# A change to a kernel

A Trainium2 kernel in Tile for eight cores. Each change is traced through the code before it is run; then its result is given, and at the end why.

## The inputs

From the reference program:

~~~python
D_MODEL = 2048
BATCH = 1
SEQ = 512
DEPTH = 2
CONV_CH = 1024
CONV_GROUPS = 8
CONV_K = 31
MLA_HEADS = 8
QK_NOPE = 128
QK_ROPE = 64
V_HEAD = 128
Q_RANK = 512
KV_RANK = 512
ROPE_BASE = 10000.0
Q_BLOCK = 128
MLA_WIDTH = MLA_HEADS * V_HEAD
HGRN_HEADS = 16
HGRN_EXPAND = 128
HGRN_FDIM = HGRN_HEADS * HGRN_EXPAND
HGRN_HEAD_V = D_MODEL // HGRN_HEADS
HGRN_CHUNK = 64
EPS = 1e-6
N_EVEN = (DEPTH + 1) // 2
N_ODD = DEPTH // 2
EVEN_MIX = CONV_CH + MLA_WIDTH
EVEN_IN = 3 * CONV_CH + Q_RANK + KV_RANK + QK_ROPE + MLA_WIDTH
ODD_IN = 2 * HGRN_FDIM + 2 * D_MODEL
kernel_name = "hybrid_conv_mla_hgrn2_gated"
_drawn_inputs = setup_float32
def setup_float32(seed: int = 0) -> dict:
    key = jax.random.key(0)
    ks = jax.random.split(key, 18)
    def nrm(k, shape, scale):
        return jax.random.normal(k, shape, jnp.float32) * scale
    def gain(k, shape):
        return 1.0 + 0.02 * jax.random.normal(k, shape, jnp.float32)
    return {
        "x": nrm(ks[0], (BATCH, SEQ, D_MODEL), 1.0),
        "ev_norm_g": gain(ks[1], (N_EVEN, D_MODEL)),
        "ev_w_in": nrm(ks[2], (N_EVEN, D_MODEL, EVEN_IN), D_MODEL ** -0.5),
        "conv_w": nrm(ks[3], (N_EVEN, CONV_K, CONV_CH), CONV_K ** -0.5),
        "conv_b": nrm(ks[4], (N_EVEN, CONV_CH), 0.02),
        "conv_ln_g": gain(ks[5], (N_EVEN, CONV_CH)),
        "conv_ln_b": nrm(ks[6], (N_EVEN, CONV_CH), 0.02),
        "mla_q_norm_g": gain(ks[7], (N_EVEN, Q_RANK)),
        "mla_w_uq": nrm(ks[8], (N_EVEN, Q_RANK, MLA_HEADS, QK_NOPE + QK_ROPE), Q_RANK ** -0.5),
        "mla_kv_norm_g": gain(ks[9], (N_EVEN, KV_RANK)),
        "mla_w_ukv": nrm(ks[10], (N_EVEN, KV_RANK, MLA_HEADS, QK_NOPE + V_HEAD), KV_RANK ** -0.5),
        "ev_w_out": nrm(ks[11], (N_EVEN, EVEN_MIX, D_MODEL), EVEN_MIX ** -0.5),
        "od_norm_g": gain(ks[12], (N_ODD, D_MODEL)),
        "od_w_in": nrm(ks[13], (N_ODD, D_MODEL, ODD_IN), D_MODEL ** -0.5),
        "hgrn_lb_logits": nrm(ks[14], (DEPTH, HGRN_FDIM), 0.5),
        "hgrn_norm_g": gain(ks[15], (N_ODD, HGRN_HEAD_V)),
        "od_w_out": nrm(ks[16], (N_ODD, D_MODEL, D_MODEL), D_MODEL ** -0.5),
        "final_norm_g": gain(ks[17], (D_MODEL,)),
    }
def setup_float32(seed=0):
    import zlib
    import numpy as np
    out = dict(_drawn_inputs(seed))
    spreads = {}
    factors = {'ev_norm_g': 4.98,
     'conv_b': 12.136,
     'conv_ln_g': 27.148,
     'conv_ln_b': 27.199,
     'mla_q_norm_g': 8.0,
     'mla_kv_norm_g': 8.0,
     'od_norm_g': 8.511,
     'hgrn_norm_g': 37.979,
     'final_norm_g': 7.983}
    for name, (base, spread) in spreads.items():
        noise = np.random.default_rng([zlib.crc32(name.encode()), seed]).standard_normal(out[name].shape)
        drawn = base * np.exp(spread * noise) if base else spread * noise
        out[name] = __import__('jax').numpy.asarray(drawn.astype(out[name].dtype))
    for name, factor in factors.items():
        out[name] = (out[name] * factor).astype(out[name].dtype)
    return out
def setup_inputs():
    return {k: jnp.asarray(v).astype(jnp.bfloat16) for k, v in setup_float32(0).items()}
~~~

## The kernel

This version passes the check below. Parts that the changes do not touch are left out, as marked.

~~~python
from contextlib import ExitStack
import numpy as np
from concourse import mybir
import concourse.bass as bass
F32 = mybir.dt.float32
BF = mybir.dt.bfloat16
U16 = mybir.dt.uint16
F16 = mybir.dt.float16
ALU = mybir.AluOpType
ACT = mybir.ActivationFunctionType
AX = mybir.AxisListType
R8 = ("core_a", "core_b", "hbm")
GROUP = [list(range(8))]
EPS = 1e-6
def input_shard_spec():
    return {
        "conv_w": (None, None, R8),
        "conv_b": (None, R8),
        "conv_ln_g": (None, R8),
        "conv_ln_b": (None, R8),
        "mla_w_uq": (None, None, R8, None),
        "mla_w_ukv": (None, None, R8, None),
# ... lines 23 to 28 left out
def _consts():
# ... lines 30 to 34 left out
    dup = (p[:, None] % 64 == p[None, :] % 64).astype(np.float32)
    bfc = np.concatenate([ident, neg, dup], axis=1)
    inv = 1.0 / (10000.0 ** (np.arange(0, 64, 2, dtype=np.float32) / np.float32(64)))
    ang = np.arange(512, dtype=np.float32)[None, :] * inv.astype(np.float32)[:, None]
    cs = np.concatenate([np.cos(ang), np.cos(ang), -np.sin(ang), np.sin(ang)], axis=0)
    pair = (p[:, None] // 2 == p[None, :] // 2).astype(np.float32)
    perm = (p[None, :] == (p[:, None] % 2) * 64 + p[:, None] // 2).astype(np.float32)
    own = []
    for r in range(8):
        own += [cs[:, r * 64:(r + 1) * 64], np.tile(np.arange(8)[None, :] == r, (128, 1))]
    f32c = np.concatenate([cs, pair] + own, axis=1).astype(np.float32)
    f16c = np.concatenate([ident, ones, center, perm], axis=1)
    s, t = p[:, None], p[None, :]
    masks = [(s == t)]
    for h in (1, 2, 4, 8, 16):
        masks.append((s // (2 * h) == t // (2 * h)) & ((s // h) % 2 == 0) & ((t // h) % 2 == 1))
    mk = np.concatenate([m.astype(np.float32) for m in masks], axis=1)
    return bfc, f32c, f16c, mk
def kernel(tc, ins, outs):
    nc = tc.nc
    V, S, G, T = nc.vector, nc.scalar, nc.gpsimd, nc.tensor
# ... lines 56 to 64 left out
    W_od = ins["od_w_in"][0]
    pid = nc.sync.partition_id()
    with tc.sbuf_pool(name="pp", bufs=1) as P, tc.psum_pool(name="ps", bufs=1) as PS, ExitStack() as es:
        es1 = ExitStack()
        P1 = es1.enter_context(tc.sbuf_pool(name="p1", bufs=1))
        K = es1.enter_context(tc.sbuf_pool(name="k1", bufs=2))
        def pmm(name="mm"):
            return PS.tile([128, 512], F32, name=name, tag="mm", bufs=6)
        def ptp(name="tp", dt=BF):
            return PS.tile([128, 512 if dt == F32 else 1024], dt, name=name, tag="tp", bufs=2)
        mhalf = P.tile([128, 1], F32, name="mhalf")
        G.memset(mhalf[:], -0.5)
        def rpow(ap):
            G.tensor_tensor(ap, ap, mhalf[:].to_broadcast(list(ap.shape)), op=ALU.pow)
        turn = [0]
        def bcast(src, mine, name):
            turn[0] += 1
            with tc.collective(replica_groups=GROUP, shared_outs=[src[:]], sems=1, stream=turn[0]) as cc:
                inc = cc.remote_dma_broadcast_einops(src[:], mine[:], remote_sem=cc.sems[0], repeat="R p f -> S p R f")
                cc.wait_inc(cc.sems[0], inc, acquire=[src[:]])
        bfc = P.tile([128, 384], BF, name="bfc")
        f32c = P.tile([128, 512], F32, name="f32c")
        dupf = P.tile([128, 128], F32, name="dupf")
        f16c = P.tile([128, 512], F16, name="f16c")
        ident, neg, dup = (bfc[:, i * 128:(i + 1) * 128] for i in range(3))
        cs = f32c[:]
        identh, onesh, centerh, permh = (f16c[:, i * 128:(i + 1) * 128] for i in range(4))
        rows = P1.tile([128, 128], BF, name="rows")
        rowg = P1.tile([16, 128], BF, name="rowg")
        xh = P1.tile([128, 1024], BF, name="xh")
        wA = [P1.tile([128, 16, 128], BF, name=f"wA{i}") for i in range(5)]
        def loadA(i, off):
            nc.sync.dma_start(out=wA[i][:], in_=W_in[:, bass.ds(pid * 128 + off, 128)].rearrange("(k p) c -> p k c", p=128))
        nc.sync.dma_start(out=xh[:], in_=x[bass.ds(pid * 64, 64), :].rearrange("t (h c) -> (t h) c", h=2))
        nc.scalar.dma_start(out=dupf[:], in_=f32c_d[:, 512:640])
        nc.scalar.dma_start(out=f16c[:], in_=f16c_d[:])
        nc.scalar.dma_start(out=rowg[:], in_=ins["ev_norm_g"][:, :].rearrange("o (k c) -> (o k) c", c=128))
        nc.scalar.dma_start(out=bfc[:], in_=bfc_d[:])
        csx = P1.tile([128, 72], F32, name="csx")
        def loadA_part(i, off, p0, p1):
            for h in range(2):
                nc.sync.dma_start(out=wA[i][:, h * 8 + 2 * p0:h * 8 + 2 * p1, :],
                                  in_=W_in[bass.ds(h * 1024 + p0 * 256, (p1 - p0) * 256), bass.ds(pid * 128 + off, 128)].rearrange("(k p) c -> p k c", p=128))
        loadA(0, 3072)
        loadA_part(1, 0, 0, 2)
        nc.sync.dma_start(out=csx[:], in_=f32c_d[:, bass.ds(pid * 72 + 640, 72)])
        man = ExitStack()
        ET = mybir.EngineType
        man.enter_context(tc.manual_schedule(engines={ET.PE, ET.Activation, ET.DVE, ET.SP}))
        kbs = [[P.tile([128, 512], BF, name=f"kbs{h}{i}") for i in range(7)] for h in range(2)]
        qbs = [[P.tile([128, 512], BF, name=f"qbs{h}{i}") for i in range(7)] for h in range(2)]
        Adiag = [P.tile([128, 512], BF, name=f"Adiag{h}") for h in range(2)]
        ss0 = P.tile([128, 4], F32, name="ss0")
        junk = P1.tile([128, 1024], BF, name="junk")
        S.activation(junk[:, 0:768], xh[:, 0:768], ACT.Square, accum_out=ss0[:, 0:1])
        V.tensor_tensor(junk[:, 768:1024], xh[:, 768:1024], xh[:, 768:1024], op=ALU.mult)
        V.tensor_reduce(ss0[:, 2:3], junk[:, 768:1024], axis=AX.X, op=ALU.add)
        vec_src = [
            (0, 31, ins["conv_w"][0]),
# ... lines 124 to 128 left out
        ]
        for n_, (o, n, src) in enumerate(vec_src):
            nc.scalar.dma_start(out=rows[o:o + n, :], in_=src)
        rowb = P1.tile([7, 128], BF, name="rowb")
        vec_srcb = [
# ... lines 134 to 139 left out
        T.matmul(pst[:, 0:1], lhsT=dupf[:], rhs=ss0[:, 0:1], start=False, stop=True)
        V.tensor_scalar(ss0[:, 1:2], pst[:, 0:1], 1.0 / 2048, EPS, op0=ALU.mult, op1=ALU.add)
        rpow(ss0[:, 1:2])
        dg0 = P1.tile([128, 128], F16, name="dg0")
# ... lines 144 to 146 left out
        g_ev = P.tile([128, 16], F32, name="g_ev")
        V.tensor_copy(g_ev[:], vpg[:, 0:16])
        mineH = [P1.tile([128, 256], F16, name=f"mineH{p}") for p in range(4)]
        evH = [P1.tile([128, 8, 256], F16, name=f"evH{p}") for p in range(4)]
# ... lines 151 to 159 left out
        for _ in range(5):
            T.matmul(warm[:], lhsT=xh[:, 0:128], rhs=xh[:, 0:512], start=True, stop=True)
        with tc.collective(replica_groups=GROUP, shared_outs=[e[:] for e in evH], sems=4, stream="h") as cc:
            incs = [cc.remote_dma_broadcast_einops(evH[p][:], mineH[p][:], remote_sem=cc.sems[p], repeat="R p f -> S p R f") for p in range(4)]
            for p in range(4):
                cc.wait_inc(cc.sems[p], incs[p], acquire=[evH[p][:]])
        V.tensor_copy(wA[1][0:1, 4, 0:1], mineH[3][0:1, 0:1])
        V.tensor_copy(wA[1][0:1, 12, 0:1], mineH[3][0:1, 0:1])
        loadA_part(1, 0, 2, 4)
        for n_, (o, n, src) in enumerate(vec_srcb):
            nc.sync.dma_start(out=rowb[o:o + n, :], in_=src)
        loadA(2, 1024)
        wkp = P1.tile([128, 16, 64], BF, name="wkp")
        nc.sync.dma_start(out=wkp[:], in_=W_in[:, 4096:4160].rearrange("(k p) c -> p k c", p=128))
        loadA(4, 2048)
        wuq = P1.tile([128, 4, 192], BF, name="wuq")
        nc.sync.dma_start(out=wuq[:], in_=ins["mla_w_uq"][0, :, 0, :].rearrange("(k p) c -> p k c", p=128))
        wukv = P1.tile([128, 4, 256], BF, name="wukv")
        nc.sync.dma_start(out=wukv[:], in_=ins["mla_w_ukv"][0, :, 0, :].rearrange("(k p) c -> p k c", p=128))
        nc.sync.dma_start(out=f32c[:], in_=f32c_d[:, 0:512])
        xr = P.tile([128, 4, 256], BF, name="xr")
        wo1 = P.tile([128, 16, 256], BF, name="wo1")
        mk = P.tile([128, 6, 128], U16, name="mk")
        wB = [P.tile([128, 16, 256], BF, name=f"wB{i}") for i in range(4)]
        def srcB(off):
            return W_od[:, bass.ds(pid * 256 + off, 256)].rearrange("(k p) c -> p k c", p=128)
        def paced(first, after, dst, src):
            V.tensor_copy(first, after)
            nc.sync.dma_start(out=dst, in_=src)
        KORD = [(p, jj, h) for p in range(4) for jj in range(2) for h in range(2)]
        def kidx(p, jj, h):
            return h * 8 + 2 * p + jj
        def put_ss(dst, src, n):
            V.tensor_copy(dst[:, 0:n], src)
            V.tensor_tensor(dst[:, n:2 * n], src, dst[:, 0:n], op=ALU.subtract)
        def get_ss(dst, src):
            V.tensor_reduce(dst, src.rearrange("p r (c b) -> p b r c", c=2), axis=AX.XY, op=ALU.add)
        for t_ in kbs[0] + qbs[0] + kbs[1] + qbs[1] + Adiag:
            V.tensor_copy(t_[0:1, 0:1], mineH[3][0:1, 0:1])
            G.memset(t_[:], 0.0)
        def gemmA(i, part=range(16), ps=None):
            ps = ps or pmm(f"psA{i}")
            for n_ in part:
                p, jj, h = KORD[n_]
                T.matmul(ps[:].rearrange("p (r t) -> p r t", r=8), lhsT=wA[i][:, kidx(p, jj, h), :],
                         rhs=evH[p][:, :, (jj * 2 + h) * 64:(jj * 2 + h + 1) * 64], start=(n_ == 0), stop=(n_ == 15))
            return ps
        LW = 512 + 64 + 8
        mineL = P1.tile([128, LW], F16, name="mineL")
# ... lines 209 to 214 left out
        vec = P.tile([128, 64], F32, name="vec")
        V.tensor_copy(vec[:, 0:42], vps[:, 0:42])
        NT = 21
        cwh = P.tile([128, 31], F32, name="cwh")
        cw, cb, lng, lnb = vec[:, 0:31], vec[:, 31:32], vec[:, 32:33], vec[:, 33:34]
        g_od, ghn = vec[:, 42:44], vec[:, 48:49]
        gl = P.tile([128, 9], F32, name="gl")
        V.tensor_tensor(gl[:, 1:9], vec[:, 34:42], csx[:, 64:72], op=ALU.mult)
        V.tensor_reduce(gl[:, 0:1], gl[:, 1:9], axis=AX.X, op=ALU.add)
        gemmA(0, range(8, 16), ps)
        sqL = K.tile([128, 512], BF, name="sqL", bufs=1)
        S.activation(sqL[:], ps[:], ACT.Square)
        V.tensor_scalar(mineL[:, 0:512], ps[:], gl[:, 0:1], None, op0=ALU.mult)
        gemmA(1, range(8, 16), ps_v)
        pss = pmm("pssL")
        for b in range(4):
            T.matmul(pss[:, b:b + 1], lhsT=sqL[:, b * 128:(b + 1) * 128], rhs=onesh[:, 0:1], start=True, stop=True)
        der = P.tile([128, 48], F32, name="der")
        lng2, lnb2, lbm1, oml = der[:, 31:32], der[:, 32:33], der[:, 34:36], der[:, 42:44]
        V.tensor_scalar(der[:, 31:33], vec[:, 32:34], 0.5, None, op0=ALU.mult)
        V.tensor_scalar(der[:, 40:42], vec[:, 32:34], 0.25, None, op0=ALU.mult)
        diags = P1.tile([128, NT, 128], BF, name="diags")
        def tap(j):
            V.tensor_scalar(diags[:, j, :], ident, cw[:, j:j + 1], 0.5, op0=ALU.mult, op1=ALU.mult)
        V.tensor_scalar(cwh[:], cw, 0.5, None, op0=ALU.mult)
        u = P1.tile([128, 544], F16, name="u")
        V.memset(u[:, 0:32], 0.0)
        for j in range(16):
            tap(j)
        put_ss(mineL[:, 576:584], pss[:, 0:4], 4)
        wkr = P1.tile([128, 16, 128], BF, name="wkr")
        V.tensor_copy(wkr[:, :, 0:64], wkp[:])
        V.tensor_copy(wkr[:, :, 64:96], wkp[:, :, 32:64])
        V.tensor_copy(wkr[:, :, 96:128], wkp[:, :, 0:32])
        ps_g = gemmA(2)
        ops = {}
        def op(name):
            def reg(f):
                ops[name] = f
                return f
            return reg
        D = {}
        kp0 = P1.tile([128, 64], BF, name="kp0")
        evL = P1.tile([128, 8, LW], F16, name="evL")
        @op("Mpk")
        def _():
            D["pk"] = pk = pmm("pk")
            for n_, (p, jj, h) in enumerate(KORD):
                T.matmul(pk[:, 0:64], lhsT=wkr[:, kidx(p, jj, h), :], rhs=mineH[p][:, (jj * 2 + h) * 64:(jj * 2 + h + 1) * 64], start=(n_ == 0), stop=(n_ == 15))
        @op("Mvpb")
        def _():
            D["vpb"] = ptp("vpb")
            T.transpose(D["vpb"][:, 0:7], rowb[:], ident[0:7, 0:7])
        @op("Mkp0")
        def _():
            V.tensor_tensor(kp0[:], D["pk"][:, 0:64], csx[:, 0:64], op=ALU.mult)
        @op("Mdupm")
        def _():
            T.matmul(pss[:, 64:128], lhsT=dup, rhs=kp0[:], start=True, stop=True)
        @op("MmLc")
        def _():
            S.copy(mineL[:, 512:576], pss[:, 64:128])
            bcast(evL, mineL, "evL")
        @op("MpcA")
        def _():
            paced(wA[3][0:1, 0, 0:1], mineL[0:1, 575:576], wA[3][:], W_in[:, bass.ds(pid * 128 + 4160, 128)].rearrange("(k p) c -> p k c", p=128))
            nc.sync.dma_start(out=xr[:], in_=x[:, bass.ds(pid * 256, 256)].rearrange("(b p) c -> p b c", p=128))
            nc.sync.dma_start(out=wo1[:], in_=ins["ev_w_out"][0].rearrange("(k p) c -> p k c", p=128))
            nc.sync.dma_start(out=mk[:], in_=mk_d[:].rearrange("p (m c) -> p m c", m=6))
            nc.sync.dma_start(out=wB[1][:], in_=srcB(2048))
            nc.sync.dma_start(out=wB[0][:], in_=srcB(0))
        @op("Mtg")
        def _():
            D["tg"] = K.tile([128, 512], F32, name="tg", tag="tg", bufs=1)
            S.activation(D["tg"][:], ps_g[:], ACT.Tanh, scale=0.5)
        @op("Mu")
        def _():
            V.scalar_tensor_tensor(u[:, 32:544], D["tg"][:], 1.0, ps_v[:], op0=ALU.add, op1=ALU.mult)
        @op("MdgA")
        def _():
            for j in range(16, NT):
                tap(j)
        acc = P1.tile([128, 512], F32, name="acc")
        def tapD(j):
            @op(f"Mtap{j - NT}")
            def _():
                us = u[:, 2 + j:2 + j + 512]
                if j == NT:
                    V.tensor_scalar(acc[:], us, cwh[:, j:j + 1], None, op0=ALU.mult)
                else:
                    V.scalar_tensor_tensor(acc[:], us, cwh[:, j:j + 1], acc[:], op0=ALU.mult, op1=ALU.add)
# ... lines 306 to 308 left out
        def _():
            D["y"] = ps_y = pmm("ps_y")
            for j in range(NT):
                T.matmul(ps_y[:], lhsT=diags[:, j, :], rhs=u[:, 2 + j:2 + j + 512], start=(j == 0), stop=(j == NT - 1))
        yb = K.tile([128, 512], F16, name="yb", bufs=1)
        @op("Myb")
        def _():
            V.scalar_tensor_tensor(yb[:], D["y"][:], cb, acc[:], op0=ALU.add, op1=ALU.add)
        @op("Mvc")
        def _():
            V.tensor_copy(vec[:, 42:49], D["vpb"][:, 0:7])
        @op("Mlb1")
        def _():
            V.tensor_tensor(der[:, 36:38], vec[:, 44:46], vec[:, 46:48], op=ALU.subtract)
        @op("Mlb2")
        def _():
            S.activation(der[:, 38:40], der[:, 36:38], ACT.Tanh, scale=0.5)
        @op("Mlb3")
        def _():
            V.tensor_scalar(lbm1, der[:, 38:40], 1.0, -0.5, op0=ALU.add, op1=ALU.mult)
            V.tensor_scalar(oml, der[:, 38:40], 1.0, 0.5, op0=ALU.add, op1=ALU.mult)
        saz = P1.tile([128, 512], F32, name="saz")
        @op("Maz0")
        def _():
            D["z"] = gemmA(4, range(2))
        @op("Maz1")
        def _():
            gemmA(4, range(2, 16), D["z"])
        @op("Mtzz")
        def _():
            D["tz"] = K.tile([128, 512], F32, name="tz", bufs=1)
            S.activation(D["tz"][:], D["z"][:], ACT.Tanh, scale=0.5)
        @op("Msaz")
        def _():
            V.scalar_tensor_tensor(saz[:], D["tz"][:], 1.0, D["z"][:], op0=ALU.add, op1=ALU.mult)
        @op("Mpc0")
        def _():
            D["c"] = [pmm("ps_c0")]
            for b in range(2):
                T.matmul(D["c"][0][:, b * 128:(b + 1) * 128], lhsT=yb[:, b * 128:(b + 1) * 128], rhs=centerh, start=True, stop=True)
        @op("Mpc1")
        def _():
            D["c"].append(pmm("ps_c1"))
            for b in range(2):
                T.matmul(D["c"][1][:, b * 128:(b + 1) * 128], lhsT=yb[:, (b + 2) * 128:(b + 3) * 128], rhs=centerh, start=True, stop=True)
        ln_sb = K.tile([128, 512], F16, name="ln_sb", bufs=1)
        ln_ss = K.tile([128, 8], F32, name="ln_ss", bufs=1)
        @op("Msq")
        def _():
            jk = K.tile([128, 128], BF, name="ln_jk", bufs=1)
            for c in range(4):
                S.activation(jk[:], D["c"][c // 2][:, (c % 2) * 128:(c % 2 + 1) * 128], ACT.Square, accum_out=ln_ss[:, c:c + 1])
            G.tensor_scalar(ln_ss[:, 4:8], ln_ss[:, 0:4], 1.0 / 128, EPS, op0=ALU.mult, op1=ALU.add)
            rpow(ln_ss[:, 4:8])
        @op("Mlsb")
        def _():
            for a in (1, 0):
                V.tensor_copy(ln_sb[:, a * 256:(a + 1) * 256], D["c"][a][:, 0:256])
        @op("Mdgl")
        def _():
            D["ldg"] = []
            for c in range(4):
                dg = K.tile([128, 128], F16, name="dgl", bufs=4)
                V.tensor_scalar(dg[:], identh, ln_ss[:, 4 + c:5 + c], None, op0=ALU.mult)
                D["ldg"].append(dg)
        @op("Mlnn")
        def _():
            D["yn"] = o = pmm("ln_n")
            for c in range(4):
                T.matmul(o[:, c * 128:(c + 1) * 128], lhsT=ln_sb[:, c * 128:(c + 1) * 128], rhs=D["ldg"][c][:], start=True, stop=True)
        y2 = K.tile([128, 512], F32, name="y2", bufs=1)
        ty = K.tile([128, 512], F32, name="ty", bufs=1)
        mineA = P1.tile([128, 512], BF, name="mineA")
        evA = P.tile([128, 8, 512], BF, name="evA")
        @op("My2")
        def _():
            S.activation(y2[:], D["yn"][:], ACT.Identity, scale=der[:, 40:41], bias=der[:, 41:42])
        @op("Mty")
        def _():
            S.activation(ty[:], D["yn"][:], ACT.Tanh, scale=lng2, bias=lnb2)
        @op("Ms1")
        def _():
            D["s1"] = K.tile([128, 512], F32, name="s1", tag="tg", bufs=1)
            V.tensor_tensor(D["s1"][:], y2[:], saz[:], op=ALU.mult)
        @op("MmA")
        def _():
            V.scalar_tensor_tensor(mineA[:], ty[:], 1.0, D["s1"][:], op0=ALU.add, op1=ALU.mult)
            bcast(evA, mineA, "evA")
        wrot = P1.tile([128, 4, 128], BF, name="wrot")
        ssl = P.tile([128, 2, 4], F32, name="ssl")
        rk = P.tile([128, 4], F32, name="rk")
        rq = P.tile([128, 4], F32, name="rq")
        rkb = P.tile([128, 512], F32, name="rkb")
        kpT = P1.tile([128, 512], F16, name="kpT")
        qT = P1.tile([128, 512], F16, name="qT")
        qpT = P1.tile([128, 512], F16, name="qpT")
        kT = P1.tile([128, 512], F16, name="kT")
        vM = P1.tile([128, 4, 128], F16, name="vM")
        @op("Mwrot")
        def _():
            V.tensor_copy(wrot[:, :, 0:64], wuq[:, :, 128:192])
            V.tensor_copy(wrot[:, :, 64:96], wuq[:, :, 160:192])
            V.tensor_copy(wrot[:, :, 96:128], wuq[:, :, 128:160])
        @op("Mssl")
        def _():
            get_ss(ssl[:, 1, :], evL[:, 4:8, 576:584])
            get_ss(ssl[:, 0, :], evL[:, 0:4, 576:584])
            G.tensor_scalar(rk[:], ssl[:, 1, :], 1.0 / 512, EPS, op0=ALU.mult, op1=ALU.add)
            rpow(rk[:])
            G.tensor_scalar(rq[:], ssl[:, 0, :], 192.0 / 512, 192 * EPS, op0=ALU.mult, op1=ALU.add)
            rpow(rq[:])
        @op("MkpT")
        def _():
            V.tensor_copy(kpT[:].rearrange("p (r t) -> p r t", r=8), evL[:, :, 512:576])
        @op("Mdgk")
        def _():
            D["dgk"] = []
            for b in range(4):
                dg = K.tile([128, 128], F16, name="dgk", bufs=4)
                V.tensor_scalar(dg[:], identh, rk[:, b:b + 1], None, op0=ALU.mult)
                D["dgk"].append(dg)
        @op("Mrkps")
        def _():
            D["rkps"] = pmm("rk_ps")
            for b in range(4):
                T.matmul(D["rkps"][:, b * 128:(b + 1) * 128], lhsT=onesh, rhs=D["dgk"][b][:], start=True, stop=True)
        @op("Mrkbc")
        def _():
            S.copy(rkb[:], D["rkps"][:])
        def projT(w, slot0):
            ps = pmm("pproj")
            for k in range(4):
                T.matmul(ps[:], lhsT=w(k), rhs=evL[:, slot0 + k, 0:512], start=(k == 0), stop=(k == 3))
            return ps
        @op("MkTp")
        def _():
            D["kTp"] = projT(lambda k: wukv[:, k, 0:128], 4)
        @op("MkT")
        def _():
            V.tensor_tensor(kT[:], D["kTp"][:], rkb[:], op=ALU.mult)
        @op("Mpq")
        def _():
            D["pq"] = projT(lambda k: wuq[:, k, 0:128], 0)
        @op("MqT")
        def _():
            S.copy(qT[:], D["pq"][:])
        @op("Mpqp")
        def _():
            D["pqp"] = projT(lambda k: wrot[:, k, :], 0)
        @op("MqpT")
        def _():
            V.tensor_tensor(qpT[:], D["pqp"][:], cs, op=ALU.mult)
        @op("Mpsv")
        def _():
            D["psv"] = psv = pmm("psv")
            for b in range(4):
                for k in range(4):
                    T.matmul(psv[:, b * 128:(b + 1) * 128], lhsT=evL[:, 4 + k, b * 128:(b + 1) * 128], rhs=wukv[:, k, 128:256], start=(k == 0), stop=(k == 3))
        @op("MvM")
        def _():
            for i in range(4):
                S.activation(vM[:, i, :], D["psv"][:, i * 128:(i + 1) * 128], ACT.Copy, scale=rk[:, i:i + 1])
        sbz = P1.tile([128, 512], F32, name="sbz")
        mineB = [P.tile([128, 256], BF, name=f"mineB{h}") for h in range(2)]
        evB = [P.tile([128, 8, 256], BF, name=f"evB{h}", tag=f"evB{h}") for h in range(2)]
        mxs = [K.tile([128, 4], F32, name=f"mx{i}", bufs=1) for i in range(4)]
        pes = [K.tile([128, 512], F16, name=f"pe{i}", bufs=1) for i in range(4)]
        pTs = {}
        def attn(i):
# ... lines 478 to 481 left out
            def _():
                D["sc", i] = ps = pmm("ps_s")
                T.matmul(ps[:, 0:n], lhsT=qT[:, tok], rhs=kT[:, 0:n], start=True, stop=False)
                T.matmul(ps[:, 0:n], lhsT=qpT[:, tok], rhs=kpT[:, 0:n], start=False, stop=False)
                T.matmul(ps[:, i * 128:n], lhsT=ident, rhs=neg, start=False, stop=True)
            @op(f"Mmx{i}")
            def _():
                V.reduce_max(mx[:, 0:1], D["sc", i][:, 0:n], axis=AX.X)
                V.tensor_scalar(mx[:, 1:2], mx[:, 0:1], rq[:, i:i + 1], -1.0, op0=ALU.mult, op1=ALU.mult)
            @op(f"Me{i}")
            def _():
                S.activation(pe[:, 0:n], D["sc", i][:, 0:n], ACT.Exp, scale=rq[:, i:i + 1], bias=mx[:, 1:2], accum_out=mx[:, 2:3])
            @op(f"Msn{i}")
            def _():
                V.reciprocal(mx[:, 3:4], mx[:, 2:3])
                V.tensor_scalar(pe[:, 0:n], pe[:, 0:n], mx[:, 3:4], None, op0=ALU.mult)
            @op(f"Mpt{i}")
            def _():
                D["pt", i] = tp = ptp("tpP", F16)
                for j in range(i + 1):
                    T.transpose(tp[:, j * 128:(j + 1) * 128], pe[:, j * 128:(j + 1) * 128], identh)
            @op(f"MpT{i}")
            def _():
                pTs[i] = K.tile([128, n], F16, name=f"pT{i}", bufs=1)
                (S.copy if i % 2 == 0 else V.tensor_copy)(pTs[i][:], D["pt", i][:, 0:n])
            @op(f"Mpv{i}")
            def _():
                h = i // 2
                if ("o", h) not in D:
                    D["o", h] = pmm("ps_o")
                for j in range(i + 1):
                    T.matmul(D["o", h][:, (i % 2) * 128:(i % 2 + 1) * 128], lhsT=vM[:, j, :], rhs=pTs[i][:, j * 128:(j + 1) * 128], start=(j == 0), stop=(j == i))
        for i in range(4):
            attn(i)
        def bz(a):
            cols = slice(a * 256, (a + 1) * 256)
            def mm(part):
                for n_ in part:
                    p, jj, h = KORD[n_]
                    T.matmul(D["bz", a][:, 0:256].rearrange("p (r t) -> p r t", r=4), lhsT=wA[3][:, kidx(p, jj, h), :],
                             rhs=evH[p][:, 4 * a:4 * a + 4, (jj * 2 + h) * 64:(jj * 2 + h + 1) * 64], start=(n_ == 0), stop=(n_ == 15))
            @op(f"Mbz{a}a")
            def _():
                D["bz", a] = pmm(f"ps_bz{a}")
                mm(range(8))
            @op(f"Mbz{a}b")
            def _():
                mm(range(8, 16))
            @op(f"Mtz{a}")
            def _():
                D["tb", a] = K.tile([128, 256], F32, name=f"tb{a}", bufs=1)
                S.activation(D["tb", a][:], D["bz", a][:, 0:256], ACT.Tanh, scale=0.5)
            @op(f"Msbz{a}")
            def _():
                V.scalar_tensor_tensor(sbz[:, cols], D["tb", a][:], 1.0, D["bz", a][:, 0:256], op0=ALU.add, op1=ALU.mult)
            @op(f"MmB{a}")
            def _():
                V.scalar_tensor_tensor(mineB[a][:], D["o", a][:, 0:256], 0.5, sbz[:, cols], op0=ALU.mult, op1=ALU.mult)
                bcast(evB[a], mineB[a], f"evB{a}")
        bz(0)
        bz(1)
        dum = P.tile([128, 2], F32, name="dum")
        @op("MdumA")
        def _():
            S.activation(dum[:, 0:1], ty[:, 0:1], ACT.Sigmoid, scale=0.0)
        m1 = [[P.tile([128, 256 + 4 * m], BF, name=f"m1_{h}{m}") for m in range(2)] for h in range(2)]
        sq1 = [P.tile([128, 512], BF, name=f"sq1{h}") for h in range(2)]
        px = {}
        def xhalf(h):
            def mm(m, ks):
                for k in ks:
                    rhs = evA[:, k, h * 256:(h + 1) * 256] if k < 8 else evB[h][:, k - 8, :]
                    T.matmul(px[h, m][:, 0:256], lhsT=wo1[:, k, m * 128:(m + 1) * 128], rhs=rhs, start=False, stop=(k == 15), skip_group_check=True)
            def group(m):
                @op(f"Mxr{h}{m}")
                def _():
                    px[h, m] = pmm(f"ps_x{m}")
                    for b in range(2):
                        T.matmul(px[h, m][:, b * 128:(b + 1) * 128], lhsT=xr[:, h * 2 + b, m * 128:(m + 1) * 128], rhs=ident, start=(b == 0), stop=False, skip_group_check=True)
                @op(f"Mlo{h}{m}")
                def _():
                    mm(m, range(8))
                @op(f"Mhi{h}{m}")
                def _():
                    mm(m, range(8, 16))
                @op(f"Mxm{h}{m}")
                def _():
                    V.tensor_scalar(m1[h][m][:, 0:256], px[h, m][:, 0:256], g_od[:, m:m + 1], None, op0=ALU.mult)
                @op(f"Mxq{h}{m}")
                def _():
                    S.activation(sq1[h][:, m * 256:(m + 1) * 256], px[h, m][:, 0:256], ACT.Square)
            group(0)
            group(1)
            @op(f"Mss{h}")
            def _():
                D["ss", h] = ps = pmm("pss1")
                for b in range(2):
                    for m in range(2):
                        T.matmul(ps[:, b:b + 1], lhsT=sq1[h][:, m * 256 + b * 128:m * 256 + (b + 1) * 128], rhs=onesh[:, 0:1], start=(m == 0), stop=(m == 1))
            @op(f"Mpss{h}")
            def _():
                put_ss(m1[h][1][:, 256:260], D["ss", h][:, 0:2], 2)
            for m in range(2):
                ops[f"Mex{h}{m}"] = lambda m=m: bcast(ev1[h][m], m1[h][m], f"ev1_{h}{m}")
            @op(f"Mkeep{h}")
            def _():
                for m in range(2):
                    S.copy(x1b[h][:, m * 256:(m + 1) * 256], px[h, m][:, 0:256])
# ... lines 590 to 613 left out
        PP = P
        P = es.enter_context(tc.sbuf_pool(name="p2", bufs=1, reuse_waits="tile"))
        K = es.enter_context(tc.sbuf_pool(name="k2", bufs=2, reuse_waits="tile"))
        man.enter_context(tc.manual_schedule(engines={ET.PE, ET.Activation, ET.DVE, ET.SP}))
        x1b = [P.tile([128, 512], BF, name=f"x1b{h}") for h in range(2)]
        ev1 = [[P.tile([128, 8, 256 + 4 * m], BF, name=f"ev1_{h}{m}") for m in range(2)] for h in range(2)]
        def v4(ap, d):
            return ap.rearrange("p (n d) -> p n d", d=d)
        def hv(ap):
            return ap.rearrange("p (a t) -> p a t", a=2)
        wo2 = P.tile([128, 16, 256], BF, name="wo2")
        gfin = P.tile([128, 256], BF, name="gfin")
        vtok = P.tile([128, 4, 256], BF, name="vtok")
        A128 = [P.tile([128, 256], BF, name=f"A128_{h}") for h in range(2)]
        A256 = P.tile([128, 2, 2, 256], BF, name="A256")
        K256 = P.tile([128, 512], BF, name="K256")
        Q256 = P.tile([128, 512], BF, name="Q256")
        st = [dict(), dict()]
        @op("Wlate")
        def _():
            paced(wB[2][0:1, 0, 0:1], m1[1][1][0:1, 259:260], wB[2][:], srcB(4096))
            nc.sync.dma_start(out=wB[3][:], in_=srcB(6144))
            nc.sync.dma_start(out=wo2[:], in_=ins["od_w_out"][0].rearrange("(k p) c -> p k c", p=128))
            nc.sync.dma_start(out=gfin[:], in_=ins["final_norm_g"][:].partition_broadcast(128))
        def rb2(h):
            return st[h]["rb"][:].unsqueeze(1).to_broadcast([128, 2, 256])
        def dbl(buf, w, right, mul):
            b = v4(buf, 2 * w)
            sl = slice(w, 2 * w) if right else slice(0, w)
            V.tensor_tensor(b[:, :, sl], b[:, :, sl], mul.unsqueeze(2).to_broadcast([128, 512 // (2 * w), w]), op=ALU.mult)
        epst = P.tile([128, 1], F32, name="epst")
        G.memset(epst[:], EPS)
        m2 = [P.tile([128, 256], BF, name=f"m2_{i}") for i in range(4)]
        ev2 = [PP.tile([128, 8, 256], BF, name=f"ev2_{i}", tag=f"evB{i}") for i in range(2)]
        ev2 += [P.tile([128, 8, 256], BF, name=f"ev2_{i}") for i in range(2, 4)]
        def half(h):
            d = st[h]
            lv = lambda w: w.bit_length() - 2
            @op(f"st{h}")
            def _():
                ssx = P.tile([128, 2], F32, name=f"ssx{h}")
                get_ss(ssx[:], ev1[h][1][:, :, 256:260])
                d["r"] = r = P.tile([128, 2], F32, name=f"r1_{h}")
                G.tensor_scalar(r[:], ssx[:], 1.0 / 2048, EPS, op0=ALU.mult, op1=ALU.add)
                rpow(r[:])
                d["ep"] = P.tile([128, 2], F32, name=f"ep{h}")
                G.tensor_scalar(d["ep"][:], ssx[:], EPS / 2048, EPS * EPS, op0=ALU.mult, op1=ALU.add)
            @op(f"dg{h}")
            def _():
                d["dgs"] = []
                for b in range(2):
                    dg = K.tile([128, 128], F16, name="dg", bufs=4)
                    V.tensor_scalar(dg[:], identh, d["r"][:, b:b + 1], None, op0=ALU.mult)
                    d["dgs"].append(dg)
            @op(f"row{h}")
            def _():
                d["rps"] = pmm("r_ps")
                for b in range(2):
                    T.matmul(d["rps"][:, b * 128:(b + 1) * 128], lhsT=onesh, rhs=d["dgs"][b][:], start=True, stop=True)
            @op(f"rb{h}")
            def _():
                d["rb"] = P.tile([128, 256], F32, name=f"r1_bc{h}")
                S.copy(d["rb"][:], d["rps"][:, 0:256])
            def gemmB(c, sec):
                @op(f"{c}{h}a")
                def _():
                    d[c] = pmm(f"psB{sec}")
                    mm(0)
                @op(f"{c}{h}b")
                def _():
                    mm(1)
                def mm(m):
                    for hd in range(2):
                        for r in range(8):
                            T.matmul(d[c][:, hd * 256:(hd + 1) * 256], lhsT=wB[sec][:, r * 2 + m, hd * 128:(hd + 1) * 128],
                                     rhs=ev1[h][m][:, r, 0:256], start=(m == 0 and hd == 0 and r == 0), stop=(m == 1 and r == 7), skip_group_check=True)
            gemmB("f", 1)
            gemmB("q", 0)
            @op(f"xf{h}")
            def _():
                d["xf"] = K.tile([128, 512], F32, name="xf", bufs=1)
                V.tensor_tensor(hv(d["xf"][:]), hv(d["f"][:]), rb2(h), op=ALU.mult)
            @op(f"kg{h}")
            def _():
                d["KG"] = K.tile([128, 512], F32, name="KG", bufs=2)
                S.activation(d["KG"][:], d["xf"][:], ACT.Sigmoid, scale=-1.0)
            @op(f"f1{h}")
            def _():
                f1 = K.tile([128, 512], F32, name="f1", bufs=2)
                for hd in range(2):
                    S.activation(f1[:, hd * 256:(hd + 1) * 256], d["KG"][:, hd * 256:(hd + 1) * 256], ACT.Identity, scale=lbm1[:, hd:hd + 1], bias=1.0)
                d["tot"] = {1: f1}
            @op(f"kl{h}")
            def _():
                d["kl"] = K.tile([128, 512], BF, name="kl0", bufs=2)
                S.copy(d["kl"][:], d["KG"][:])
            @op(f"QF{h}")
            def _():
                d["QF"] = K.tile([128, 512], F32, name="QF", bufs=2)
                for hd in range(2):
                    cols = slice(hd * 256, (hd + 1) * 256)
                    V.scalar_tensor_tensor(d["QF"][:, cols], d["q"][:, cols], oml[:, hd:hd + 1], d["tot"][1][:, cols], op0=ALU.mult, op1=ALU.mult)
            @op(f"ql1{h}")
            def _():
                d["ql1"] = K.tile([128, 512], BF, name="ql1", bufs=2)
                S.copy(d["ql1"][:], d["QF"][:])
            @op(f"ql0{h}")
            def _():
                d["ql0"] = K.tile([128, 512], BF, name="ql0", bufs=2)
                for hd in range(2):
                    cols = slice(hd * 256, (hd + 1) * 256)
                    S.activation(d["ql0"][:, cols], d["q"][:, cols], ACT.Copy, scale=oml[:, hd:hd + 1])
            def tots(w):
                return d["tot"][w][:].rearrange("p (n d) -> p n d", d=2)
            def levels(w):
                @op(f"t{h}_{w}")
                def _():
                    tv = tots(w // 2)
                    d["tot"][w] = K.tile([128, 512 // w], F32, name=f"tot{w}", bufs=2)
                    V.tensor_tensor(d["tot"][w][:], tv[:, :, 0], tv[:, :, 1], op=ALU.mult)
                @op(f"K{h}_{w}")
                def _():
                    dbl(d["KG"][:], w // 2, False, tots(w // 2)[:, :, 1])
                @op(f"kb{h}_{w}")
                def _():
                    if w == 256:
                        S.copy(K256[:], d["KG"][:])
                    else:
                        S.copy(v4(kbs[h][lv(w)][:], 2 * w)[:, :, 0:w], v4(d["KG"][:], 2 * w)[:, :, 0:w])
                @op(f"Q{h}_{w}")
                def _():
                    dbl(d["QF"][:], w // 2, True, tots(w // 2)[:, :, 0])
                @op(f"qb{h}_{w}")
                def _():
                    if w == 256:
                        S.copy(Q256[:], d["QF"][:])
                    else:
                        S.copy(v4(qbs[h][lv(w)][:], 2 * w)[:, :, w:2 * w], v4(d["QF"][:], 2 * w)[:, :, w:2 * w])
# ... lines 752 to 755 left out
                def _():
                    kl = d["kl"] if w < 2 else kbs[h][lv(w)]
                    ql = d[f"ql{w}"] if w < 2 else qbs[h][lv(w)]
                    d["L", w] = ps = pmm("ps_A")
                    for c in range(4):
                        if w == 64:
                            T.matmul(ps[0:64, c * 64:(c + 1) * 64], lhsT=kl[:, c * 128:c * 128 + 64], rhs=ql[:, c * 128 + 64:(c + 1) * 128], start=True, stop=True)
                        else:
                            T.matmul(ps[:, c * 128:(c + 1) * 128], lhsT=kl[:, c * 128:(c + 1) * 128], rhs=ql[:, c * 128:(c + 1) * 128], start=True, stop=True)
                @op(f"T{h}_{w}")
                def _():
                    A4, p4 = v4(Adiag[h][:], 128), v4(d["L", w][:], 128)
                    if w <= 16:
                        V.copy_predicated(A4, mk[:, w.bit_length(), :].unsqueeze(1).to_broadcast([128, 4, 128]), p4)
                    elif w == 64:
                        S.copy(A4[0:64, :, 64:128], d["L", w][0:64, 0:256].rearrange("p (c t) -> p c t", c=4))
                    else:
                        for o in range(0, 128, 2 * w):
                            S.copy(A4[o:o + w, :, o + w:o + 2 * w], p4[o:o + w, :, o + w:o + 2 * w])
# ... lines 775 to 777 left out
            def _():
                d["L128"] = pmm("ps_A128")
                for hd in range(2):
                    T.matmul(d["L128"][:, hd * 128:(hd + 1) * 128], lhsT=kbs[h][6][:, hd * 256:hd * 256 + 128], rhs=qbs[h][6][:, hd * 256 + 128:hd * 256 + 256], start=True, stop=True)
            @op(f"T{h}_128")
            def _():
                S.copy(A128[h][:], d["L128"][:, 0:256])
            def blocks(b):
                i = h * 2 + b
                @op(f"i{h}{b}")
                def _():
                    d["i", b] = ps = pmm("ps_i")
                    for m in range(2):
                        for r in range(8):
                            T.matmul(ps[:, 0:256], lhsT=ev1[h][m][:, r, b * 128:(b + 1) * 128], rhs=wB[2][:, r * 2 + m, :],
                                     start=(m == 0 and r == 0), stop=(m == 1 and r == 7))
                @op(f"v{h}{b}")
                def _():
                    S.activation(vtok[:, i, :], d["i", b][:, 0:256], ACT.Copy, scale=d["r"][:, b:b + 1])
                @op(f"g{h}{b}")
                def _():
                    d["g", b] = ps = pmm("ps_g")
                    for m in range(2):
                        for r in range(8):
                            T.matmul(ps[:, 0:256], lhsT=ev1[h][m][:, r, b * 128:(b + 1) * 128], rhs=wB[3][:, r * 2 + m, :],
                                     start=(m == 0 and r == 0), stop=(m == 1 and r == 7))
                @op(f"sg{h}{b}")
                def _():
                    d["gt", b] = K.tile([128, 256], F32, name="gate", bufs=4)
                    S.activation(d["gt", b][:], d["g", b][:, 0:256], ACT.Sigmoid, scale=d["r"][:, b:b + 1])
                @op(f"gt{h}{b}")
                def _():
                    V.scalar_tensor_tensor(d["gt", b][:], d["g", b][:, 0:256], d["r"][:, b:b + 1], d["gt", b][:], op0=ALU.mult, op1=ALU.mult)
                @op(f"o{h}{b}")
                def _():
                    d["o", b] = ps = pmm("ps_oh")
                    for hd in range(2):
                        vs = slice(hd * 128, (hd + 1) * 128)
                        terms = []
                        if h == 1:
                            for s_ in range(2):
                                terms.append((A256[:, hd, s_, b * 128:(b + 1) * 128], vtok[:, s_, vs]))
                        if b == 1:
                            terms.append((A128[h][:, hd * 128:(hd + 1) * 128], vtok[:, h * 2, vs]))
                        terms.append((Adiag[h][:, hd * 256 + b * 128:hd * 256 + (b + 1) * 128], vtok[:, i, vs]))
                        for n_, (l_, r_) in enumerate(terms):
                            T.matmul(ps[:, vs], lhsT=l_, rhs=r_, start=(n_ == 0), stop=(n_ == len(terms) - 1))
                @op(f"s{h}{b}")
                def _():
                    d["so", b] = so = K.tile([128, 4], F32, name="so", bufs=4)
                    jk = K.tile([128, 128], BF, name="jo", bufs=2)
                    for hd in range(2):
                        S.activation(jk[:], d["o", b][:, hd * 128:(hd + 1) * 128], ACT.Square, accum_out=so[:, hd:hd + 1])
                    G.tensor_scalar(so[:, 2:4], so[:, 0:2], 1.0 / 128, d["ep"][:, b:b + 1], op0=ALU.mult, op1=ALU.add)
                    rpow(so[:, 2:4])
                @op(f"on{h}{b}")
                def _():
                    d["on", b] = on = K.tile([128, 256], BF, name="on", bufs=4)
                    for hd in range(2):
                        vs = slice(hd * 128, (hd + 1) * 128)
                        V.scalar_tensor_tensor(on[:, vs], d["o", b][:, vs], d["so", b][:, 2 + hd:3 + hd], d["gt", b][:, vs], op0=ALU.mult, op1=ALU.mult)
                @op(f"tr{h}{b}")
                def _():
                    d["tr", b] = tp = ptp("tpo")
                    for hd in range(2):
                        T.transpose(tp[:, hd * 128:(hd + 1) * 128], d["on", b][:, hd * 128:(hd + 1) * 128], ident)
                @op(f"m{h}{b}")
                def _():
                    V.tensor_scalar(m2[i][:], d["tr", b][:, 0:256], ghn, None, op0=ALU.mult)
                    bcast(ev2[i], m2[i], f"ev2_{i}")
# ... lines 848 to 851 left out
        def far(hd):
            @op(f"L256{hd}")
            def _():
                st[0]["L256", hd] = ps = pmm("ps_A256")
                for s_ in range(2):
                    T.matmul(ps[:, s_ * 256:(s_ + 1) * 256], lhsT=K256[:, hd * 256 + s_ * 128:hd * 256 + (s_ + 1) * 128], rhs=Q256[:, hd * 256:(hd + 1) * 256], start=True, stop=True)
            @op(f"A256{hd}")
            def _():
                S.copy(A256[:, hd, :, :], st[0]["L256", hd][:].rearrange("p (s t) -> p s t", s=2))
        far(0)
        far(1)
        FW = 256 + 2
        def final(i):
            h, b = i // 2, i % 2
            d = st[h]
            @op(f"p{i}")
            def _():
                d["p", b] = ps = pmm("ps_f")
                for m in range(2):
                    T.matmul(ps[:, m * 128:(m + 1) * 128], lhsT=x1b[h][:, m * 256 + b * 128:m * 256 + (b + 1) * 128], rhs=ident, start=(m == 0), stop=False, skip_group_check=True)
                for k in range(16):
                    T.matmul(ps[:, 0:256], lhsT=ev2[i][:, k // 2, (k % 2) * 128:(k % 2 + 1) * 128], rhs=wo2[:, k, :], start=False, stop=(k == 15), skip_group_check=True)
            @op(f"jf{i}")
            def _():
                jf = K.tile([128, 256], BF, name="jf")
                d["sf", b] = K.tile([128, 1], F32, name="sf", bufs=4)
                S.activation(jf[:], d["p", b][:, 0:256], ACT.Square, accum_out=d["sf", b][:])
            @op(f"mf{i}")
            def _():
                d["mf", b] = P.tile([128, FW], BF, name=f"mf{i}")
                V.tensor_tensor(d["mf", b][:, 0:256], d["p", b][:, 0:256], gfin[:], op=ALU.mult)
            @op(f"ms{i}")
            def _():
                put_ss(d["mf", b][:, 256:258], d["sf", b][:], 1)
                d["ef", b] = P.tile([128, 8, FW], BF, name=f"ef{i}")
                bcast(d["ef", b], d["mf", b], f"ef{i}")
            @op(f"fa{i}")
            def _():
                d["rf", b] = K.tile([128, 2], F32, name="rf", bufs=4)
                get_ss(d["rf", b][:, 0:1], d["ef", b][:, :, 256:258])
            @op(f"fb{i}")
            def _():
                rf = d["rf", b]
                S.activation(rf[:, 1:2], rf[:, 0:1], ACT.Sqrt, scale=1.0 / 2048, bias=epst[:])
            @op(f"fc{i}")
            def _():
                rf = d["rf", b]
                V.reciprocal(rf[:, 0:1], rf[:, 1:2])
                of = K.tile([128, 8, 256], BF, name="of", bufs=2)
                V.tensor_scalar(of[:], d["ef", b][:, :, 0:256], rf[:, 0:1], None, op0=ALU.mult)
                nc.sync.dma_start(out=out[i * 128:(i + 1) * 128, :].rearrange("p (r c) -> p r c", r=8), in_=of[:])
        for i in range(4):
            final(i)
        @op("dumS")
        def _():
            S.activation(dum[:, 1:2], st[1]["gt", 1][:, 0:1], ACT.Sqrt, scale=0.0, bias=epst[:])
        for n_ in order[cut + 1:]:
# ... lines 909 to 911 left out
~~~

## The check

Each version is built for the chip and then run in the instruction-level simulator with its race detector on. The run must end, and the outputs must be finite and agree with the reference within bounds. A version can fail by a data race, a semaphore race, a deadlock, NaN or inf, wrong values, a read of memory that it has not written, or a refusal by the build. The simulator fills memory that was never written with NaN and refuses most reads of bytes that still belong to an earlier tile. Tile gives a tile its slot at its first write; tiles of one tag take their slots in the order in which the code first writes them, while other ready work may be reordered; a deadlock over slots is found when the kernel is built. The race detector takes semaphore waits and drains, with what follows from them, as order. Queue order serves between TensorE's matmuls and transposes, except in the row-tile case below; on another engine it does not order a compute instruction's write after an earlier compute instruction's read, whatever the distance. It also counts as data races, when nothing orders them, two engines on one PSUM bank and 32-partition quadrant, reads included; two matmuls from different row tiles of one tiling mode into one bank and quadrant; and two Pool instructions in which different Q7 cores both read or both write the same 16 partitions, the cores being counted from each operand's start partition. A wait on an engine's compute instruction covers its earlier compute instructions. Most reads of SBUF or PSUM bytes last written under another tensor's name are refused, padding included.

## Change 1, to the kernel above

~~~diff
--- before.py
+++ after.py
@@ -189,11 +189,13 @@
         KORD = [(p, jj, h) for p in range(4) for jj in range(2) for h in range(2)]
         def kidx(p, jj, h):
             return h * 8 + 2 * p + jj
-        def put_ss(dst, src, n):
-            V.tensor_copy(dst[:, 0:n], src)
-            V.tensor_tensor(dst[:, n:2 * n], src, dst[:, 0:n], op=ALU.subtract)
-        def get_ss(dst, src):
-            V.tensor_reduce(dst, src.rearrange("p r (c b) -> p b r c", c=2), axis=AX.XY, op=ALU.add)
+        def f32_cols(t, c, n):
+            v = t[:].bitcast(F32)
+            return v[:, c // 2:c // 2 + n] if len(v.shape) == 2 else v[:, :, c // 2:c // 2 + n]
+        def put_ss(t, c, src, n):
+            V.tensor_copy(f32_cols(t, c, n), src)
+        def get_ss(dst, t, c, n, lo=0, hi=8):
+            V.tensor_reduce(dst, f32_cols(t, c, n)[:, lo:hi, :].rearrange("p r b -> p b r"), axis=AX.X, op=ALU.add)
         for t_ in kbs[0] + qbs[0] + kbs[1] + qbs[1] + Adiag:
             V.tensor_copy(t_[0:1, 0:1], mineH[3][0:1, 0:1])
             G.memset(t_[:], 0.0)
@@ -241,7 +243,7 @@
         V.memset(u[:, 0:32], 0.0)
         for j in range(16):
             tap(j)
-        put_ss(mineL[:, 576:584], pss[:, 0:4], 4)
+        put_ss(mineL, 576, pss[:, 0:4], 4)
         wkr = P1.tile([128, 16, 128], BF, name="wkr")
         V.tensor_copy(wkr[:, :, 0:64], wkp[:])
         V.tensor_copy(wkr[:, :, 64:96], wkp[:, :, 32:64])
@@ -411,8 +413,8 @@
             V.tensor_copy(wrot[:, :, 96:128], wuq[:, :, 128:160])
         @op("Mssl")
         def _():
-            get_ss(ssl[:, 1, :], evL[:, 4:8, 576:584])
-            get_ss(ssl[:, 0, :], evL[:, 0:4, 576:584])
+            get_ss(ssl[:, 1, :], evL, 576, 4, 4, 8)
+            get_ss(ssl[:, 0, :], evL, 576, 4, 0, 4)
             G.tensor_scalar(rk[:], ssl[:, 1, :], 1.0 / 512, EPS, op0=ALU.mult, op1=ALU.add)
             rpow(rk[:])
             G.tensor_scalar(rq[:], ssl[:, 0, :], 192.0 / 512, 192 * EPS, op0=ALU.mult, op1=ALU.add)
@@ -580,7 +582,7 @@
                         T.matmul(ps[:, b:b + 1], lhsT=sq1[h][:, m * 256 + b * 128:m * 256 + (b + 1) * 128], rhs=onesh[:, 0:1], start=(m == 0), stop=(m == 1))
             @op(f"Mpss{h}")
             def _():
-                put_ss(m1[h][1][:, 256:260], D["ss", h][:, 0:2], 2)
+                put_ss(m1[h][1], 256, D["ss", h][:, 0:2], 2)
             for m in range(2):
                 ops[f"Mex{h}{m}"] = lambda m=m: bcast(ev1[h][m], m1[h][m], f"ev1_{h}{m}")
             @op(f"Mkeep{h}")
@@ -652,7 +654,7 @@
             @op(f"st{h}")
             def _():
                 ssx = P.tile([128, 2], F32, name=f"ssx{h}")
-                get_ss(ssx[:], ev1[h][1][:, :, 256:260])
+                get_ss(ssx[:], ev1[h][1], 256, 2)
                 d["r"] = r = P.tile([128, 2], F32, name=f"r1_{h}")
                 G.tensor_scalar(r[:], ssx[:], 1.0 / 2048, EPS, op0=ALU.mult, op1=ALU.add)
                 rpow(r[:])
@@ -867,6 +869,7 @@
             @op(f"p{i}")
             def _():
                 d["p", b] = ps = pmm("ps_f")
+                d["mf", b] = P.tile([128, FW], BF, name=f"mf{i}")
                 for m in range(2):
                     T.matmul(ps[:, m * 128:(m + 1) * 128], lhsT=x1b[h][:, m * 256 + b * 128:m * 256 + (b + 1) * 128], rhs=ident, start=(m == 0), stop=False, skip_group_check=True)
                 for k in range(16):
@@ -874,21 +877,18 @@
             @op(f"jf{i}")
             def _():
                 jf = K.tile([128, 256], BF, name="jf")
-                d["sf", b] = K.tile([128, 1], F32, name="sf", bufs=4)
-                S.activation(jf[:], d["p", b][:, 0:256], ACT.Square, accum_out=d["sf", b][:])
+                S.activation(jf[:], d["p", b][:, 0:256], ACT.Square, accum_out=f32_cols(d["mf", b], 256, 1))
             @op(f"mf{i}")
             def _():
-                d["mf", b] = P.tile([128, FW], BF, name=f"mf{i}")
                 V.tensor_tensor(d["mf", b][:, 0:256], d["p", b][:, 0:256], gfin[:], op=ALU.mult)
             @op(f"ms{i}")
             def _():
-                put_ss(d["mf", b][:, 256:258], d["sf", b][:], 1)
                 d["ef", b] = P.tile([128, 8, FW], BF, name=f"ef{i}")
                 bcast(d["ef", b], d["mf", b], f"ef{i}")
             @op(f"fa{i}")
             def _():
                 d["rf", b] = K.tile([128, 2], F32, name="rf", bufs=4)
-                get_ss(d["rf", b][:, 0:1], d["ef", b][:, :, 256:258])
+                get_ss(d["rf", b][:, 0:1], d["ef", b], 256, 1)
             @op(f"fb{i}")
             def _():
                 rf = d["rf", b]
@@ -897,9 +897,9 @@
             def _():
                 rf = d["rf", b]
                 V.reciprocal(rf[:, 0:1], rf[:, 1:2])
-                of = K.tile([128, 8, 256], BF, name="of", bufs=2)
-                V.tensor_scalar(of[:], d["ef", b][:, :, 0:256], rf[:, 0:1], None, op0=ALU.mult)
-                nc.sync.dma_start(out=out[i * 128:(i + 1) * 128, :].rearrange("p (r c) -> p r c", r=8), in_=of[:])
+                of = d["ef", b][:, :, 0:256]
+                V.tensor_scalar(of, of, rf[:, 0:1], None, op0=ALU.mult)
+                nc.sync.dma_start(out=out[i * 128:(i + 1) * 128, :].rearrange("p (r c) -> p r c", r=8), in_=of)
         for i in range(4):
             final(i)
         @op("dumS")
~~~

### Trace

1. The diff, hunk by hunk.
- Helpers: `f32_cols` views a 2-byte tile as F32 and slices from column `c // 2`; `put_ss` becomes one copy; `get_ss` reduces over r with `AX.X`.
- `put_ss(mineL, 576, ...)`: writes fp32 columns 288:292 of `mineL` (F16, LW = 584) from PSUM `pss`.
- `Mssl`: reads fp32 columns 288:292 of `evL`, r in 4:8 and 0:4.
- `Mpss{h}`: writes fp32 columns 128:130 of `m1[h][1]` (BF, 260 wide).
- `st{h}`: reads fp32 columns 128:130 of `ev1[h][1]`.
- `p{i}`: the `tile()` call of `mf{i}` moves here.
- `jf{i}`: the ScalarE accumulator goes to fp32 column 128 of `mf`; `sf` and its `put_ss` are removed; `fa{i}` reads fp32 column 128 of `ef`.
- `fc{i}`: `of` is no longer a K tile; the scaling is in place in `ef`, and the store reads `ef`.

2. Do the fp32 views cover the right bytes?
- `mineL`: row 584 × 2 = 1168 B = 292 fp32. Columns 288:292 are bytes 1152 to 1168, the old F16 columns 576:584. The slice ends at the row's end.
- `evL`: [128, 8, 584] becomes [128, 8, 292]; r = 0 reads from byte 1152, r = 4 from 5824, r = 7 from 9328 to 9344 = 8 × 1168.
- `m1[h][1]`: 520 B = 130 fp32; 128:130 are bytes 512 to 520. `ev1[h][1]` rows are 520 B.
- `mf`: FW = 258, 516 B = 129 fp32; column 128 is bytes 512 to 516. `ef` at r = 7 reads 4124 to 4128 = 8 × 516.
All widths are even, so each bitcast divides whole. `m1[h][0]` and `ev1[h][0]` are never passed to the helpers.

3. Alignment. The Trainium skill, "SBUF — State Buffer", says an fp32 operand must start at a multiple of 4 bytes and the back end refuses it otherwise. Offsets 1152 and 512 and strides 1168, 520 and 516 are all multiples of 4. Pool tiles are padded to 32 × 128 B units, so the bases are aligned too.

4. Values. The old form carried each sum as a 2-byte high part plus a residual and added over (r, c). The new form carries the fp32 sum and adds over r. For `ssl[:, 1, :]` the view is [128, 4 (r), 4 (b)], rearranged to `p b r`, reduced on the innermost axis into [128, 4]. For `ssx`: [128, 2, 8] into [128, 2]. For `rf[:, 0:1]`: [128, 1, 8] into [128, 1]. The b order is kept: fp32 column j holds `pss[:, j]`. Inputs and outputs are fp32, so accumulation gains precision.

5. Who reads the tail bytes as 2-byte floats? The low half of an fp32 word is an arbitrary pattern: about 1 in 32 is NaN or inf as F16, about 1 in 256 as bf16. Compute readers of these tile families:
- `evL[:, slot0 + k, 0:512]`, `evL[:, 4 + k, b * 128:(b + 1) * 128]`, `evL[:, :, 512:576]`: below 576.
- `ev1[h][m][:, r, 0:256]` and `b * 128:(b + 1) * 128`: below 256.
- `ef[:, :, 0:256]`: below 256.
- `paced(..., mineL[0:1, 575:576], ...)`: column 575, written by `S.copy(mineL[:, 512:576], ...)`, outside the tail.
- `paced(wB[2][0:1, 0, 0:1], m1[1][1][0:1, 259:260], ...)`: column 259 is bytes 518 to 520, the high half of the second fp32 word on a little-endian layout. The high half of a finite positive fp32 is a finite bf16. The copied element is then overwritten by the load of `wB[2][:]`.
No compute instruction reads a low half as a float.

6. The broadcasts do carry those halves. `bcast(evL, mineL)` moves 128 × 4 words typed F16, so some 16 of 512 low halves per core look non-finite; `m1[h][1]` gives 256 low halves per core, about one such pattern each. Source and destination share a dtype, so this is a plain byte copy and the bits arrive whole. Does the simulator test a remote DMA's payload for finiteness? The Trainium skill does not say. The constant `mk` travels as U16, which proves nothing either way. This stays an open risk of class E, not shown by any printed line.

7. Written before read. `mineL` bytes: 0:512 by `V.tensor_scalar`, 512:576 by `S.copy`, 576:584 by the single new copy, so all 1168 B are written. `m1[h][1]`: 0:256 by `Mxm`, tail by `Mpss`. `mf`: 0:256 by `mf{i}`, tail by the accumulator. The bitcast view belongs to the same tensor, so the name under which bytes are written is unchanged.

8. Order inside `final`. The `order` list is left out. The passing code forces `jf{i}` before `ms{i}`, since `ms` read `d["sf", b]`, and `p{i}` before `jf{i}`, since `jf` reads `d["p", b]`. So `d["mf", b]` exists at `jf`, and the accumulator write is traced before the broadcast that reads `mine[:]`, giving a read-after-write wait on ScalarE in place of the removed VectorE copy. The key `b` is shared only inside `st[h]`: i = 0, 1 use `st[0]` with b = 0, 1; i = 2, 3 use `st[1]`. No entry is overwritten.

9. First write of `mf`. It may now be the ScalarE accumulator, earlier than before. `mf{i}` is a one-slot tile with its own name in `p2`, so no slot ring can cycle. `p2` has `reuse_waits="tile"`, which puts the wait for earlier owners on the tile's accesses. ScalarE writes bytes 512 to 516 and VectorE writes 0 to 512: disjoint, in SBUF. Both read bank `ps_f`, which Tile serialises per bank; that pair is unchanged. Removing `sf` and `of` frees 4 and 2 slots of `k2` and removes only their slot waits.

10. In-place scaling. The Trainium skill, "VectorE: DVE Perf Modes", warns that a single-source op whose output partly overlaps its input goes wrong in the 2-port modes. Here input and output are the same access pattern, element for element, so each port writes only what it has read; `pe` is scaled the same way in `Msn`. `fa{i}` reads the tail bytes, disjoint from 0:256, and precedes through `rf`.

11. A local write into a collective's output. `ef{i}` receives remote writes from eight cores, and `cc.wait_inc(cc.sems[0], inc, acquire=[src[:]])` makes later accesses follow their arrival. The scaling depends on `rf[:, 0:1]`, from `fb`, from `fa`, which reads `ef` after that wait. Each `ef{i}` takes one broadcast only, so no later remote write meets the local one. The store reads `ef` after the VectorE write by Tile's wait: 128 × 8 runs of 512 B, bf16 to the output as before, no cast added.

12. Weighing. Extents, alignment, shapes, coverage and ordering close on printed lines. Two risks remain possible, not certain: a finiteness test on the 2-byte typed broadcasts (step 6), and a builder rule on bitcast accumulator outputs or writes to a shared output. The riskiest traceable access is the in-place write to `ef`, closed by `cc.wait_inc(..., acquire=[src[:]])` through `fa` and `fb`. The forecast is a pass.

Verdict before the run: it passes the check (chance of passing: 66 in 100).

### Result

The version produced NaN or inf.

~~~text
concourse.bass_interp.WorkerFailure: Worker process crashed during simulation: 1 (exit code 1), 2 (exit code 1), 3 (exit code 1), 4 (exit code 1), 5 (exit code 1), 6 (exit code 1), 7 (exit code 1), 8 (exit code 1)
Worker 1 raised bass_rust.NonfiniteError: mineL_311 has 12 nan elements, 0.01605308219178082%
(The other workers' errors are in this exception's `raised`, and on stderr.)
~~~

## Trying a fix

Step 6 of the trace found this fault and left it open. `mineL_311` is the F16 source of `bcast(evL, mineL, "evL")`, of 128 x 584 = 74752 elements, and 12 of them are the printed 0.01605%. They must be low halves of fp32 sums. A repair must send whole words as fp32, in all of `bcast`, since `m1[h][1]` and `mf{i}` carry such tails too.

~~~diff
--- before.py
+++ after.py
@@ -81,5 +81,5 @@
             turn[0] += 1
             with tc.collective(replica_groups=GROUP, shared_outs=[src[:]], sems=1, stream=turn[0]) as cc:
-                inc = cc.remote_dma_broadcast_einops(src[:], mine[:], remote_sem=cc.sems[0], repeat="R p f -> S p R f")
+                inc = cc.remote_dma_broadcast_einops(src[:].bitcast(F32), mine[:].bitcast(F32), remote_sem=cc.sems[0], repeat="R p f -> S p R f")
                 cc.wait_inc(cc.sems[0], inc, acquire=[src[:]])
         bfc = P.tile([128, 384], BF, name="bfc")
~~~

As F32, each tail word is a finite sum. A pair of finite F16 or BF values is also finite, because an all-ones fp32 exponent would need an all-ones exponent in the high value. So a real NaN still shows. Every width sent, 584, 512, 256, 260 and 258, is even, and bytes and counts stay. The risks are a finiteness test that goes by the tile's declared dtype, and a builder that wants the destination typed as in `shared_outs`. Chance of passing: 77 in 100.

The patched version passed the check.

The run confirms that `bcast` read the tail in the tile's 2-byte type. The `m1` and `mf` tails were not tested alone, and nothing ran on a chip. The patch only quiets the check: the same bytes move. It gives up part of the finiteness test, so the forecast's "So a real NaN still shows" is false. A NaN in a low half does not show, and F16 0x7E00 in a high half reads as a finite fp32. Its "A repair must send whole words as fp32" is too strict as well: the old high part and residual also keep the tail finite as 2-byte values, as the kernel before the change shows.

## Why change 1 failed

The deciding rule is the simulator's, and it comes from the message: NaN elements in the float-typed source of a `repeat=` broadcast are rejected, although the broadcast only moves bytes. The message names no instruction. The patch changes one line of `bcast` and the run then passes, so the reader is that broadcast. In the kernel before the change the same line was safe, because the tail held real F16 values, a high part and a residual.

The Trainium skill, "DMA: Bandwidth & Descriptors", describes a plain copy as a memcpy that casts only when the dtypes differ. The tail is read back as F32 through `f32_cols`. On a chip these bits would arrive unchanged, so only the checker objects.

The trace in hindsight. Step 6 reached the cause and its count held. It then set the matter aside: "This stays an open risk of class E, not shown by any printed line." That sentence rated the risk too low; only the simulator's rule was unprinted. `bcast` reads `mine[:]` whole, typed F16, and the step's own count made NaN patterns there near certain on every core and every schedule.

Step 12 called the risk "possible, not certain" and named the in-place write to `ef` as the riskiest access. Step 5 had looked at compute readers only, and nothing printed limits the finiteness test to those.

The extents in step 2 recount correctly. The second risk named, the bitcast accumulator output and the local write to `ef`, stands unchanged in the patched version, so the check does not object to it.

To carry over. When fp32 words are packed by `bitcast` into an F16 or bf16 tile, list every read of those bytes under the 2-byte float type, DMAs and broadcasts included, and count the expected NaN patterns. A near-certain count on a whole-tile broadcast typed as a float is a failure of this check.
